# A change to a kernel

A Trainium2 kernel in raw Bass. Each change is traced through the code before it is run; then its result is given, and at the end why.

## The inputs

From the reference program:

~~~python
D_MODEL = 1024
BATCH = 1
SEQ = 512
DEPTH = 2
GRID_W = 64
CTX_LEN = 256
N_MIXERS = 2
N_ATTN_LAYERS = (DEPTH + N_MIXERS - 1) // N_MIXERS
N_RET_LAYERS = DEPTH // N_MIXERS
HEAD_DIM = 64
N_HEADS = D_MODEL // HEAD_DIM
N_KV_HEADS = N_HEADS // 4
GQA_GROUP = N_HEADS // N_KV_HEADS
WINDOW = 128
ATTN_BLOCK = 128
ATTN_PROJ = (N_HEADS + 2 * N_KV_HEADS) * HEAD_DIM
RET_HEADS = D_MODEL // 256
RET_QK_DIM = D_MODEL // RET_HEADS
RET_V_DIM = 2 * D_MODEL // RET_HEADS
RET_VWIDTH = 2 * D_MODEL
RET_CHUNK = 128
RET_PROJ = 2 * D_MODEL + 2 * RET_VWIDTH
D_FF = -(-8 * D_MODEL // (3 * 256)) * 256
ROPE_BASE = 10000.0
EPS = 1e-6
NEG_INF = -1e30
HY_WIDTH = D_MODEL // 4
HY_GROUPS = 4
ATT_WIDTH = D_MODEL // 2
ATT_HEADS = 4
ATT_HEAD_DIM = ATT_WIDTH // (2 * ATT_HEADS)
POOL_WINDOWS = (2, 4, 8, 16)
POOL_WIDTH = D_MODEL - HY_WIDTH - ATT_WIDTH
POOL_GROUP = POOL_WIDTH // len(POOL_WINDOWS)
IN_WIDTH = 3 * HY_WIDTH + 3 * ATT_WIDTH + POOL_WIDTH
ROPE_THETA = 500000.0
def setup_inputs(seed=0):
    out = dict(first_inputs(seed))
    for name, value in second_inputs(seed + 1).items():
        if name != "x":
            out[name + "_2"] = value
    return out
def setup_inputs(seed=0):
    import zlib
    import numpy as np
    out = dict(_drawn_inputs(seed))
    spreads = {}
    factors = {'norm1_g': 4.291,
     'norm2_g': 4.164,
     'attn_q_norm': 8.0,
     'attn_k_norm': 8.0,
     'attn_sink': 8.0,
     'ret_gn_g': 6.874,
     'hy_conv_b_2': 3.981,
     'hy_fb1_2': 5.807,
     'hy_freq1_2': 5.002,
     'hy_fb2_2': 4.341,
     'hy_freq2_2': 5.056,
     'att_lq1_2': 8.0,
     'att_lk1_2': 4.78,
     'att_lk2_2': 9.41,
     'att_subln_g_2': 3.531,
     'pool_b_2': 7.455,
     'pool_scale_2': 3.926,
     'moe_bgc_2': 5.582,
     'moe_bgf_2': 28.236,
     'ple_bg_2': 27.55,
     'att_lq2_2': 3.278}
    for name, (base, spread) in spreads.items():
        noise = np.random.default_rng([zlib.crc32(name.encode()), seed]).standard_normal(out[name].shape)
        drawn = base * np.exp(spread * noise) if base else spread * noise
        out[name] = jnp.asarray(drawn.astype(out[name].dtype))
    for name, factor in factors.items():
        out[name] = (out[name] * factor).astype(out[name].dtype)
    return out
~~~

## The kernel

This version passes the check below. Parts that the changes do not touch are left out, as marked.

~~~python
import math
from contextlib import ExitStack
import numpy as np
import concourse.bass as bass
from concourse import mybir
from concourse.alu_op_type import AluOpType as ALU
F32 = mybir.dt.float32
F32R = mybir.dt.float32r
ACT = mybir.ActivationFunctionType
AX = mybir.AxisListType
P = 128
D = 1024
S = 512
# ... lines 14 to 45 left out
def _plan():
    plan = [("att", 20), ("ff0", 66), ("ret", 64), ("ff1", 66)]
# ... lines 48 to 73 left out
        return NOTHING if self.e is None else self.e.matmul(o, w, x, start=first, stop=last)
# ... lines 75 to 101 left out
        return NOTHING if self.e is None else self.e.dma_start(o, i, cond=used)
# ... lines 103 to 105 left out
        return 0 if self.e is None else self.e.value_load(x, min_val=low, max_val=high)
# ... lines 107 to 126 left out
        self.aps, self.n, self.place, self.back, self.before = aps, 0, {}, {}, ()
# ... lines 128 to 142 left out
def build(nc, io, out):
    ctx = ExitStack()
    with ctx:
# ... lines 146 to 168 left out
        SCR = sb("SCR", [P, 9, 512])
# ... lines 170 to 385 left out
                            m.then_inc(*pe_done.done(key + (parts[i][0],), *([("unit", u)] if i == len(parts) - 1 else [])))
        def pe_outputs(pe, key, kt, parts, x, ready, order=None):
            order = order or range(kt)
            outs = [[take_bank(pe, key + (m, j), n) for j, _, n in parts] for m in range(2)]
            for m, k in [(m, k) for m in range(2) for k in range(kt - 1)] + [(0, kt - 1), (1, kt - 1)]:
                w = next_block(pe)
                for j, _, n in parts:
                    for count in ready(order[k], j):
                        pe.wait_ge(*count)
                xs = [x(order[k], j) for j, _, n in parts]
                for o, (hi, lo) in zip(outs[m], xs):
                    pe.matmul(o, w[0], hi, k == 0, False)
                    pe.matmul(o, w[0], lo, False, False)
                for i, (o, (hi, lo)) in enumerate(zip(outs[m], xs)):
                    events = [key + (m, parts[i][0])] if k == kt - 1 else []
                    events += left() if i == len(parts) - 1 else []
                    t = pe.matmul(o, w[1], hi, False, k == kt - 1)
                    if events:
                        t.then_inc(*pe_done.done(*events))
            for m in range(2, 8):
                pe_project(pe, key + (m,), kt, parts, lambda k, j: x(order[k], j))
        def three(pe, o, w, x, first, last, events=()):
            pe.matmul(o, w[0], x[0], first, False)
            pe.matmul(o, w[0], x[1], False, False)
            m = pe.matmul(o, w[1], x[0], False, last)
            if events:
                m.then_inc(*pe_done.done(*events))
        def h_pair(k, j):
            return HS[j].pair(k)
        def h_ready(s):
            return lambda k, j: [act_done.at(("hi", s, k, j)), (pool_done if k % 2 else dve_done).at(("lo", s, k, j))]
        def pe_tokens(pe, key, tl, us):
            j, c = (0, tl * P) if tl < 4 else (1, (tl - 4) * P)
            o = take_bank(pe, key)
            for k in range(8):
                w = [x.rearrange("p (k c) -> p k c", k=4)[:, k % 4, :] for x in us[k // 4]]
                three(pe, o[:, 0:256], HS[j].pair(k, c, P), w, k == 0, k == 7, [key] if k == 7 else ())
        sq_ring = ring([scr(4), scr(5), scr(6)])
        ACC = {0: scr(8), 1: scr(7, L)}
        def act_square(act, s, k, j, n, x, *counts):
            q = sq_ring.take(("sq", s, k, j))[:, 0:n]
            for count in (*sq_ring.empty(("sq", s, k, j)), *counts):
                act.wait_ge(*count)
            act.activation(q, x, ACT.Square).then_inc(*act_done.done(("sq", s, k, j)))
        def dve_add(dve, s, k, j, n):
            if k == 0:
                return
            a = ACC[j][:, 0:n]
            q = sq_ring.of(("sq", s, k, j))[:, 0:n]
            before = a if k > 1 else sq_ring.of(("sq", s, 0, j))[:, 0:n]
            dve.wait_ge(*act_done.at(("sq", s, k, j)))
            dve.wait_ge(*dve_done.now())
            dve.tensor_tensor(a, before, q, ALU.add).then_inc(*dve_done.done(("sum", s, k, j)))
            sq_ring.give(("sq", s, k, j), dve_done.now())
            if k == 1:
                sq_ring.give(("sq", s, 0, j), dve_done.now())
        def pe_mean(pe, s, j, n):
            o = take_bank(pe, ("mean", s, j), n)
            pe.wait_ge(*dve_done.at(("sum", s, 7, j)))
            pe.matmul(o, MEAN[1024][:, :], ACC[j][:, 0:n], True, True).then_inc(*pe_done.done(("mean", s, j)))
        h_ring = ring([scr(0), scr(1), scr(2), scr(3)])
        def act_root(act, s, j, n, eps):
            r = sq_ring.take(("rr", s, j))[:, 0:n]
            for count in sq_ring.empty(("rr", s, j)):
                act.wait_ge(*count)
            act.wait_ge(*pe_done.at(("mean", s, j)))
            act.activation(r, bank.of(("mean", s, j))[:, 0:n], ACT.Sqrt, bias=eps).then_inc(*act_done.done(("rr", s, j)))
            bank.give(("mean", s, j), act_done.now())
        def dve_root(dve, s, j, n):
            r = sq_ring.of(("rr", s, j))[:, 0:n]
            dve.wait_ge(*act_done.at(("rr", s, j)))
            dve.reciprocal(r, r).then_inc(*dve_done.done(("rr", s, j)))
            dve.wait_ge(*dve_done.now())
        def dve_norm(dve, s, k, j, n, A, B, *counts):
            h = h_ring.take(("h", s, k, j))[:, 0:n]
            for count in (*h_ring.empty(("h", s, k, j)), *counts):
                dve.wait_ge(*count)
            r = sq_ring.of(("rr", s, j))[:, 0:n]
            dve.scalar_tensor_tensor(h, XS[j][:, k, :], A[:, k:k + 1], r, ALU.mult, ALU.mult).then_inc(
                *dve_done.done(("h", s, k, j)))
# ... lines 466 to 473 stand in the diff
            dve.scalar_tensor_tensor(HS[j].lo[:, k, :], h, B[:, k:k + 1], HS[j].hf[:, k, :], ALU.add, ALU.subtract).then_inc(
                *dve_done.done(("lo", s, k, j)))
            h_ring.give(("h", s, k, j), dve_done.now())
        def act_norm(act, s, k, j, n, B):
            h = h_ring.of(("h", s, k, j))[:, 0:n]
            act.wait_ge(*dve_done.at(("h", s, k, j)))
            act.activation(HS[j].hi[:, k, :], h, ACT.Identity, bias=B[:, k:k + 1]).then_inc(*act_done.done(("hi", s, k, j)))
            if k % 2:
                act.wait_ge(*act_done.now())
                act.activation(h, h, ACT.Identity, bias=B[:, k:k + 1]).then_inc(*act_done.done(("hb", s, k, j)))
        def pool_norm(pool, s, k, j, n):
            if k % 2 == 0:
                return
            h = h_ring.of(("h", s, k, j))[:, 0:n]
            pool.wait_ge(*act_done.at(("hb", s, k, j)))
            pool.tensor_tensor(HS[j].lo[:, k, :], h, HS[j].hf[:, k, :], ALU.subtract).then_inc(
                *pool_done.done(("lo", s, k, j)))
            h_ring.give(("h", s, k, j), pool_done.now())
        def free_h(eng, s):
            eng.wait_ge(*pe_done.at(("h used", s)))
        def rms_pe(pe, s, parts):
            for j, _, n in parts:
                pe_mean(pe, s, j, n)
        def rms_groups(s, parts):
            return [[part] for part in parts] if s == "ret" else [parts]
        def rms_act(act, s, parts, B, before):
            for group in rms_groups(s, parts):
                for j, _, n in group:
                    act_root(act, s, j, n, EPS6)
                free_h(act, before)
                for k in range(8):
                    for j, _, n in group:
                        act_norm(act, s, k, j, n, B[:, 8 * j:8 * j + 8])
        def rms_dve(dve, s, parts, A, B, before):
            for group in rms_groups(s, parts):
                for j, _, n in group:
                    dve_root(dve, s, j, n)
                free_h(dve, before)
# ... lines 512 to 518 stand in the diff
                for k in range(8):
                    for j, _, n in group:
                        pool_norm(pool, s, k, j, n)
        def dve_residual(dve, s, m, parts, gate, before):
            for j, _, n in parts:
                dve.wait_ge(*pe_done.at((s, "out", m, j)))
                if before is not None:
                    dve.wait_ge(*dve_done.at(("x", before, j, m)))
                x = XS[j][:, m, :]
                dve.scalar_tensor_tensor(x, bank.of((s, "out", m, j))[:, 0:n], gate(j, m), x, ALU.mult, ALU.add).then_inc(
                    *dve_done.done(("x", s, j, m)))
                bank.give((s, "out", m, j), dve_done.now())
        RING = [BF[:, i * 1024:i * 1024 + 1024] for i in range(12)]
        RING1 = [BF[:, 2944 + i * 1024:3968 + i * 1024] for i in range(6)]
        CROW = BF[:, 9088:11136].rearrange("p (j k) -> p j k", j=2)
        DUMP = SCR[:, 4:6, :].rearrange("p a b -> p (a b)"), SCR[:, 6:8, :].rearrange("p a b -> p (a b)")
        ADA = [BF[:, 12288:12800], SM[:, 512:1024]]
        cact = sm(16)
        mods = [sm(96).rearrange("p (j m) -> p j m", j=2) for _ in range(2)]
        AB = [[(sm(16), sm(16)) for _ in range(2)] for _ in range(2)]
        def sp_ada(sp):
            load_unit(sp, 0)
            load_unit(sp, 1)
            for m in range(48):
                if m >= 12:
                    sp.wait_ge(*pe_done.at(("ada", m - 12)))
                sp.dma_start(RING[m % 12], io["ada0"][m]).then_inc(*ada_in[m % 12].done(("ada", m), by=16))
                if m in (16, 20, 24):
                    load_unit(sp, 2 + (m - 16) // 4)
        def sp_ada1(sp, m):
            sp.wait_ge(*(dve_done.at(("ada1", m - 6)) if m >= 6 else dve_done.at("attention over")))
            sp.dma_start(RING1[m % 6], io["ada1"][m]).then_inc(*ada_in[m % 6].done(("ada1", m), by=16))
        def pe_ada(pe):
            pe.wait_ge(*prm_in.at("all"))
            pe.wait_ge(*dve_done.at("constants"))
            pe.wait_ge(*act_done.at("cact"))
            for c in range(12):
                o = take_bank(pe, ("ada", c))
                for q in range(4):
                    r = 4 * c + q
                    pe.wait_ge(*ada_in[r % 12].at(("ada", r)))
                    u = RING[r % 12].rearrange("p (k c) -> p k c", k=2)
                    pe.matmul(o[0:2, :], cact[:, 4 * q:4 * q + 2], u[:, 0, :], q == 0, False)
                    pe.matmul(o[0:2, :], cact[:, 4 * q + 2:4 * q + 4], u[:, 1, :], False, q == 3).then_inc(
                        *pe_done.done(("ada", r)))
                if c:
                    pe_ada_turn(pe, c - 1)
                if c == 4:
                    rms_pe(pe, "att", XP)
                    pe_done.mark(("h used", "start"))
            pe_ada_turn(pe, 11)
        def pe_ada_turn(pe, c):
            o = take_bank(pe, ("adaT", c))
            pe.wait_ge(*act_done.at(("ada", c)))
            for q in range(4):
                t = pe.transpose(o[:, 2 * q:2 * q + 2], ADA[c % 2][0:2, q * P:q * P + P], IDT[0:2, 0:2])
            t.then_inc(*pe_done.done(("adaT", c)))
        def act_start(act):
            act.dma_start(PRM[:, :], io["prm"]).then_inc(*prm_in.done(by=16))
            act.dma_start(IDT[:, :], io["ident"]).then_inc(*prm_in.done("all", by=16))
            act.dma_start(XF[:, :], io["xt"]).then_inc(*x_in.done("x", by=16))
            act.wait_ge(*prm_in.at("all"))
            act.wait_ge(*dve_done.at("constants"))
            act.activation(cact, pc("cc", 0, 16), ACT.Silu).then_inc(*act_done.done("cact"))
            act.activation(IDR[:, :], IDT[:, :], ACT.Copy).then_inc(*act_done.done("idr"))
            for k in range(8):
                for j, _, n in XP:
                    act_square(act, "att", k, j, n, XS[j][:, k, :], x_in.at("x"))
            hi_upto(act, "start")
        def act_ada_row(act, c):
            act.wait_ge(*pe_done.at(("ada", 4 * c + 3)))
            if c >= 2:
                act.wait_ge(*pe_done.at(("adaT", c - 2)))
            act.activation(ADA[c % 2][0:2, :], bank.of(("ada", c))[0:2, :], ACT.Copy).then_inc(*act_done.done(("ada", c)))
            bank.give(("ada", c), act_done.now())
        def act_ada(act):
            act_start(act)
            for c in range(5):
                act_ada_row(act, c)
            for j, _, n in XP:
                act_root(act, "att", j, n, EPS6)
            B = AB[0][0][1]
            act.wait_ge(*dve_done.at(("AB", 0, 0)))
            todo = [(k, j, n) for j, _, n in XP for k in range(8)]
            for c in range(5, 12):
                for k, j, n in todo[3 * (c - 5):3 * (c - 4)]:
                    act_norm(act, "att", k, j, n, B[:, 8 * j:8 * j + 8])
                act_ada_row(act, c)
            act.wait_ge(*pe_done.at(("ada", 37)))
            act_constants(act, "c_l0", "c_a", 0, "c_l0")
        def dve_scales(dve, i, q, j):
            A, B = AB[i][q // 3]
            dve.scalar_tensor_tensor(A[:, 8 * j:8 * j + 8], mods[i][:, j, 8 * (q + 1):8 * (q + 2)], 1.0,
                                     pc("n2" if q else "n1", 8 * i, 8), ALU.add, ALU.mult).then_inc(*dve_done.done())
            dve.tensor_copy(B[:, 8 * j:8 * j + 8], mods[i][:, j, 8 * q:8 * q + 8]).then_inc(*dve_done.done(("AB", i, q)))
        def dve_ada(dve):
            dve.memset(EPS6, 1e-6).then_inc(*dve_done.done())
            dve.memset(EPS5, 1e-5).then_inc(*dve_done.done())
            dve.memset(ONE, 1.0).then_inc(*dve_done.done())
            for n in MEAN:
                dve.memset(MEAN[n][:, :], 1.0 / n).then_inc(*dve_done.done())
            dve.memset(BD64[:, :], 0.0).then_inc(*dve_done.done())
            dve.wait_ge(*dve_done.now())
            dve.memset(BD64[0:64, 0:64], 1.0 / 64).then_inc(*dve_done.done())
            dve.memset(BD64[64:128, 64:128], 1.0 / 64).then_inc(*dve_done.done("constants"))
            dve.wait_ge(*prm_in.at("all"))
            for k in range(8):
                for j, _, n in XP:
                    dve_add(dve, "att", k, j, n)
            def turned(c):
                dve.wait_ge(*pe_done.at(("adaT", c)))
                for j in range(2):
                    v = bank.of(("adaT", c))[:, 0:8].rearrange("p (m j) -> p j m", j=2)[:, j, :]
                    dve.tensor_tensor(mods[0][:, j, 4 * c:4 * c + 4], v, pc("ada_b", 4 * c, 4), ALU.add).then_inc(
                        *dve_done.done())
                bank.give(("adaT", c), dve_done.now())
            for c in range(4):
                turned(c)
            dve.wait_ge(*dve_done.now())
            dve_scales(dve, 0, 0, 0)
            dve_scales(dve, 0, 0, 1)
            dve.wait_ge(*dve_done.now())
            A, B = AB[0][0]
            for j, _, n in XP:
                dve_root(dve, "att", j, n)
            todo = [(k, j, n) for j, _, n in XP for k in range(8)]
            for c in range(4, 12):
                for k, j, n in todo[3 * max(c - 5, 0):3 * max(c - 4, 0)]:
                    dve_norm(dve, "att", k, j, n, A[:, 8 * j:8 * j + 8], B[:, 8 * j:8 * j + 8])
                    dve_norm_lo(dve, "att", k, j, n, B[:, 8 * j:8 * j + 8])
                turned(c)
            dve.wait_ge(*dve_done.now())
            dve_scales(dve, 0, 3, 0)
            dve_scales(dve, 0, 3, 1)
        def dve_ada1(dve, m):
            dve.wait_ge(*const_in["c_f"].at("crow"))
            dve.wait_ge(*act_done.at("crow"))
            dve.wait_ge(*ada_in[m % 6].at(("ada1", m)))
            for j in range(2 if m < 16 else 1):
                if m:
                    dve.wait_ge(*dve_done.at(("ada1", m - 1, min(j, 1 if m < 17 else 0))))
                dve.tensor_tensor_reduce(DUMP[j], RING1[m % 6], CROW[:, j, :], 1.0, 0.0, ALU.mult, ALU.add,
                                         mods[1][:, j, m:m + 1]).then_inc(*dve_done.done(("ada1", m), ("ada1", m, j)))
            if m == 47:
                dve.wait_ge(*dve_done.now())
                for j, n in ((0, 48), (1, 16)):
                    dve.tensor_tensor(mods[1][:, j, 0:n], mods[1][:, j, 0:n], pc("ada_b", 48, n), ALU.add).then_inc(
                        *dve_done.done())
                dve.wait_ge(*dve_done.now())
                dve_scales(dve, 1, 0, 0)
                dve_scales(dve, 1, 0, 1)
                dve_scales(dve, 1, 3, 0)
        def pool_ada(pool):
            lo_upto(pool, "pool", "start")
            for j, _, n in XP:
                for k in range(8):
                    pool_norm(pool, "att", k, j, n)
        COS, SIN = BF[:, 0:512], BF[:, 512:1024]
        MSK = BF[:, 1024:1280].rearrange("p (a b) -> p a b", a=2)
        MSR = BFR[:, 12800:13056].rearrange("p (a b) -> p a b", a=2)
        KHH, KLL = (BFR[:, a:a + 3072].rearrange("p (g t) -> p g t", g=4) for a in (1280, 4352))
        KHF = BFR[:, 1280:4352].bitcast(F32).rearrange("p (g t) -> p g t", g=4)
        VD = BF[:, 7424:9728].rearrange("p (a c) -> p a c", a=6)
        PTB = [BF[:, 9728 + 512 * i:10240 + 512 * i] for i in range(4)]
        DG = [BFR[:, 11776 + 512 * i:12288 + 512 * i] for i in range(2)]
        OP = [[Pair(a, 2, S), Pair(a + 2048, 2, L)] for a in (12288, 12288, 12288, 0)]
        QS = RT[:, 15360:18432].rearrange("p (h t) -> p h t", h=4)
        QF = RTF[:, 15360:18432].rearrange("p (h t) -> p h t", h=4)
        flat = SCR[:, :, :].rearrange("p a b -> p (a b)")
        ESD = [flat[:, 3072 + 512 * i:3584 + 512 * i] for i in range(2)]
        SV, REC = [flat[:, 4096 + 256 * i:4352 + 256 * i] for i in range(2)], BF[:, 1024:1280]
        SIDE = SM[:, 640:832]
        sinkp, sink8 = sm(16), sm(16)
        mx, arg, es = (SM[:, c:c + 24] for c in (864, 888, 912))
        dmax = SM[:, 840:864]
        dmaxr = SM[:, 840:864].bitcast(F32R)
        ONER = WG[:, 0, 0:P]
        HEADS = [("k", m) for m in range(2)] + [("q", m) for m in range(8)]
        def hn(i, role, j):
            if role == "q1":
                v = fin(i)
            else:
                c = 768 * int(role == "rr")
                v = BF[:, 9728 + c:10496 + c] if i in (1, 3) else flat[:, 1536 + c:2304 + c]
            return v[:, 0:S] if j == 0 else v[:, S:T_ALL]
        def hn_before(i):
            return {0: None, 1: None, 2: 0, 3: 1, 4: 2}.get(i, i - 1)
        def fin(i):
            if i in (2, 3):
                return BF[:, 9728 + 768 * i:10496 + 768 * i]
            return flat[:, 768 * (i % 2):768 * (i % 2) + 768]
        def pe_head(pe, key, outs=None):
            if outs is None:
                outs = [take_bank(pe, key + (j,), n) for j, _, n in XP]
            pe_project_to(pe, outs, key, 8, XP, h_pair, h_ready("att"))
        def pe_project_to(pe, outs, key, kt, parts, x, ready):
            for k in range(kt):
                w = next_block(pe)
                for j, _, n in parts:
                    for count in ready(k, j):
                        pe.wait_ge(*count)
                for o, (j, _, n) in zip(outs, parts):
                    hi, lo = x(k, j)
                    pe.matmul(o, w[0], hi, k == 0, False)
                    pe.matmul(o, w[0], lo, False, False)
                for i, (o, (j, _, n)) in enumerate(zip(outs, parts)):
                    hi, lo = x(k, j)
                    events = [key + (j,)] if k == kt - 1 else []
                    events += left() if i == len(parts) - 1 else []
                    t = pe.matmul(o, w[1], hi, False, k == kt - 1)
                    if events:
                        t.then_inc(*pe_done.done(*events))
        def head_bank(key, j):
# ... lines 732 to 738 left out
        def pe_head_mean(pe, key):
            i = HEADS.index(key)
            for j, _, n in XP:
                if i < 4:
                    take_bank(pe, ("hm", key, j), n)
                else:
# ... lines 745 to 748 left out
                    if i >= 6 and j == 0:
                        pe.wait_ge(*dve_done.at(("x", "att", i // 2 - 3, 1, 6)))
# ... lines 751 to 887 left out
        def pe_values(pe, g, t):
# ... lines 889 to 895 left out
            elif jt == 0 and blk == 1 and g:
                pe.wait_ge(*dve_done.at(("x", "att", g - 1, 0, OUT_EARLY[g - 1] - 2)))
# ... lines 898 to 902 left out
        def pe_att(pe):
# ... lines 904 to 942 left out
            pe_done.mark(("h used", "att"))
        def pe_next_head(pe, g, m):
            key = ("q", 2 * g + 2 + m)
            for j in range(2):
# ... lines 947 to 949 left out
                elif g:
                    pe.wait_ge(*dve_done.at(("x", "att", g - 1, j, 7)))
# ... lines 952 to 958 left out
        def pe_att_out(pe, g, m):
            a, b = out_banks(g, m)
            if (g, m) in OUT_LATE:
# ... lines 962 to 964 left out
                for j in range(2):
                    pe.wait_ge(*dve_done.at(("x", "att", *((2, j, 3) if n < 3 else (OUT_LATE[n - 3][0], j, OUT_LATE[n - 3][1])))))
# ... lines 967 to 973 left out
            else:
                for j in range(2):
                    pe.wait_ge(*dve_done.at(("x", "att", g, j, m - 2)))
            pe_project_to(pe, [PS[:, a, :], PS[:, b, 0:L]], ("att", "out", g, m), 2, XP, lambda k, j: OP[g][j].pair(k),
# ... lines 978 to 980 left out
        def act_att(act):
# ... lines 982 to 1010 left out
            for g in range(4):
                for blk in range(6):
                    act_sink(act, g, blk)
                    if g and blk == 3:
                        hi_upto(act, ("att", "out", g - 1, 3, 1))
                if 0 < g < 3:
                    hi_upto(act, ("att", "out", g - 1, 7, 1))
# ... lines 1018 to 1040 left out
            for g, m in OUT_LATE:
                hi_upto(act, ("att", "out", g, m, 1))
                for j, _, n in XP if g == 3 else ():
                    act_square(act, "ff0", m, j, n, XS[j][:, m, :], dve_done.at(("x", "att", 3, j, m)))
# ... lines 1045 to 1137 left out
        def dve_att_out(dve, g, m):
            for j, _, n in XP:
                key = ("att", "out", g, m, j)
                dve.wait_ge(*pe_done.at(key))
                if g:
                    dve.wait_ge(*dve_done.at(("x", "att", g - 1, j, m)))
                x = XS[j][:, m, :]
                dve.scalar_tensor_tensor(x, PS[:, out_banks(g, m)[j], 0:n], mods[0][:, j, 16 + m:17 + m], x, ALU.mult, ALU.add).then_inc(
                    *dve_done.done(("x", "att", g, j, m), ("x", "att", j, m)))
# ... lines 1147 to 1166 left out
        def pool_att(pool):
# ... lines 1168 to 1178 left out
            for g in range(4):
# ... lines 1180 to 1185 left out
                if g:
                    lo_upto(pool, "pool", ("att", "out", g - 1, OUT_EARLY[g - 1] - 1, 1))
# ... lines 1188 to 1203 left out
            for g, m in OUT_LATE:
                lo_upto(pool, "pool", ("att", "out", g, m, 1))
# ... lines 1206 to 1526 left out
            own()
            dve.tensor_tensor(e2, e2, e3, ALU.mult).then_inc(*dve_done.done())
            own()
            dve.tensor_tensor(e3, e2, e2, ALU.mult).then_inc(*dve_done.done())
            dve.memset(e4, 1.0 / 19).then_inc(*dve_done.done())
            for n in range(17, 0, -2):
                own()
                dve.tensor_tensor(e4, e4, e3, ALU.mult).then_inc(*dve_done.done())
                own()
                dve.tensor_scalar(e4, e4, 1.0 / n, None, ALU.add).then_inc(*dve_done.done())
            own()
            dve.tensor_tensor(e4, e4, e2, ALU.mult).then_inc(*dve_done.done())
            dve.tensor_scalar(lg, dl, 0.0, None, ALU.min).then_inc(*dve_done.done())
            own()
            dve.scalar_tensor_tensor(lg, e4, -2.0, lg, ALU.mult, ALU.add).then_inc(*dve_done.done())
            own()
            dve.tensor_scalar(lgL, lg[:, 0:4], float(L), None, ALU.mult).then_inc(*dve_done.done())
            dve.tensor_scalar(lgS, lg[:, 4:8], float(S), None, ALU.mult).then_inc(*dve_done.done())
            dve.tensor_scalar(nlb, lg[:, 4:8], -1.0, None, ALU.mult).then_inc(*dve_done.done())
            own()
            dve.wait_ge(*const_in["c_a"].at("c_l1"))
        def pool_ret(pool):
            rms_pool(pool, "ret", XP, "ff0")
            for h in range(4):
                for isk, m in ret_qk():
                    key = ("rqk", h, isk, m, 0)
                    lo_upto(pool, "pool", key)
                    s1, s2 = turn_ring.of(key)
                    pool.wait_ge(*dve_done.at(key))
                    if h:
                        pool.wait_ge(*pe_done.at(("rs", h - 1, 5)))
                    pool.tensor_tensor((kR if isk else qR)[:, m, 0:S], s1, s2, ALU.add).then_inc(*pool_done.done(key))
                    turn_ring.give(key, pool_done.now())
                for half in range(2):
                    for tl in range(6):
                        lo_upto(pool, "pool", ("rv", h, half, tl))
                    if half == 0:
                        pool.wait_ge(*act_done.at(("M1", h)))
                        pool.tensor_tensor(M1[:, 384:512], M1[:, 384:512], IDT[:, :], ALU.add).then_inc(*pool_done.done())
                        pool.wait_ge(*act_done.at(("CY", h)))
                        pool.tensor_tensor(CX, CX, CY, ALU.add).then_inc(*pool_done.done(("M2", h)))
                lo_upto(pool, "pool", ("rg", h, 1, 0))
                for e in range(4):
                    if e == 2:
                        lo_upto(pool, "pool", ("rg", h, 2, 0))
                    pool.wait_ge(*act_done.at(("ry", h, e)))
                    if h:
                        pool.wait_ge(*pe_done.at(("y used", h - 1)))
                    pool.tensor_tensor(YP.lo[:, e, :], OS[e], YP.hf[:, e, :], ALU.subtract).then_inc(
                        *pool_done.done(("ry", h, e)))
                lo_upto(pool, "pool", ("rg", h, 3, 0))
                for m in range(8):
                    lo_upto(pool, "pool", ("ret", "out", h, m, 0))
        X = XS[0]
        def pe_layer_norm(pe, s):
            o = take_bank(pe, ("mu", s))
            pe.wait_ge(*dve_done.at(("sum", s, 7, 0)))
            pe.matmul(o, MEAN[1024][:, :], ACC[0], True, True).then_inc(*pe_done.done(("mu", s)))
            pe_variance(pe, s)
        def pe_variance(pe, s):
            o = take_bank(pe, ("mean", s, 0))
            for k in range(8):
                pe.wait_ge(*act_done.at(("sq", s, k, 0)))
                events = [("mean", s, 0)] if k == 7 else []
                pe.matmul(o, MEAN[1024][:, :], sq_ring.of(("sq", s, k, 0)), k == 0, k == 7).then_inc(*pe_done.done(*events))
                sq_ring.give(("sq", s, k, 0), pe_done.now())
        def act_layer_norm(act, s, b, before):
            for k in range(8):
                act_square(act, s, k, 0, S, X[:, k, :], dve_done.at(("c", s, k)))
            act_root(act, s, 0, S, EPS5)
            free_h(act, before)
            for k in range(8):
                act_norm(act, s, k, 0, S, b)
        def dve_layer_norm(dve, s, g, b, before):
            dve.wait_ge(*pe_done.at(("mu", s)))
            dve.wait_ge(*dve_done.now())
            for k in range(8):
                dve.tensor_tensor(X[:, k, :], X[:, k, :], bank.of(("mu", s)), ALU.subtract).then_inc(*dve_done.done(("c", s, k)))
            bank.give(("mu", s), dve_done.now())
            dve_root(dve, s, 0, S)
# ... lines 1607 to 1613 stand in the diff
                pool_norm(pool, s, k, 0, S)
        def ln_parts(name, i):
            a = 8 * i if name != "ln0" else 0
            return pc(name + "g", a, 8), pc(name + "b", a, 8)
        def h_stage(i):
            return "ln0" if i == 0 else ("ln2", 0)
        COS2, SIN2 = BF[:, 0:512], BF[:, 512:1024]
        ICN = BF[:, 1024:2048].rearrange("p (a t) -> p a t", a=2)
        ALT = BF[:, 2048:2049]
        pw, lq, wg = BF[:, 2056:2312], BF[:, 2312:2568], BF[:, 2568:2728]
        VK = BF[:, 2728:6824].rearrange("p (a b c) -> p a b c", a=4, b=2)
        q2 = BF[:, 6824:8872].rearrange("p (a t) -> p a t", a=4)
        k2 = BF[:, 8872:10920].rearrange("p (a t) -> p a t", a=4)
        vv = BF[:, 10920:12968].rearrange("p (a t) -> p a t", a=4)
        WIN = BF[:, 6824:8872].rearrange("p (a t) -> p a t", a=4)
        ZT = BF[0:33, 8872:9384]
        fws = BF[0:33, 9384:9448], BF[0:64, 9448:9512]
        fw3 = BF[0:64, 9512:10024]
        uflat = XF[:, 0:3096]
        uh = uflat.rearrange("p (a t) -> p a t", a=6)
        YF = XF[:, 0:2048].rearrange("p (a c) -> p a c", a=8)
        x0 = XF[:, 3096:4120].rearrange("p (a t) -> p a t", a=2)
        vT = XF[:, 4120:5144].rearrange("p (a t) -> p a t", a=2)
        Y2 = Pair(8192, 8, S)
        rn, la, subg = SM[:, 488:490], SM[:, 490:494], SM[:, 494:495]
        nlam = la[:, 3:4]
        mx2, nm2, ss2, rs2 = (SM[:, 496 + 4 * k:500 + 4 * k] for k in range(4))
        vn = SM[:, 512:1024]
        HID = [(scr(0)[0:64, :], scr(1)[0:64, :]), (scr(2)[0:64, :], scr(3)[0:64, :])]
        FILT, FSQ = [scr(4), scr(6)], [scr(5), scr(7)]
        ROT = [(scr(0), scr(1)), (scr(2), scr(3))]
        CONV = scr(8)
        POOLED = [(scr(4), scr(5), scr(6)), (scr(7), scr(8), scr(4))]
        FTV, FTT = [scr(5), scr(7)], [scr(1), scr(3)]
        HYO = [scr(6), scr(4)]
        AT2, ON, ORR = [scr(5), scr(7)], [scr(4), scr(6)], scr(8)
        AR = [VK[:, k, c, :] for k in range(4) for c in range(2)]
        PB = [uflat[:, 512 * k:512 * k + 512] for k in range(6)]
        def qk_table():
            table, n = {}, 0
            for it in range(19):
                if it < 16:
                    m = max(n, 16 * max(it // 4 - 1, 0))
                    table[("before", it)], n = (n, m), m
                    m = max(n, min(n + (2 if it else 0), 32))
                    table[("after", it)], n = (n, m), m
                if it >= 6 and it % 4 == 2:
                    for j in range(4):
                        m = max(n, min(n + 4, 32))
                        table[("turn", (it - 6) // 4, j)], n = (n, m), m
            return table
        QK = qk_table()
        def qk_tiles(place):
            a, b = QK[place]
            return [2 + x // 2 + 4 * (x % 2) for x in range(a // 8, b // 8)]
        def rot_set(m):
            return ROT[int(m >= 4)]
        def pe_mix(pe, i):
            pe.wait_ge(*const_in["c_f"].at(("c_f", i)))
            pe.wait_ge(*const_in["c_a"].at(("c_2", i)))
            pe_hidden(pe, i, 0, ZT)
            pe_project_pair(pe, [("u", i, 0), ("u", i, 1)], XO, h_ready(h_stage(i)))
            pe_hidden(pe, i, 1, HID[0][1])
            for m in range(2, 6):
                pe_project(pe, ("u", i, m), 8, XO, h_pair)
                if m == 2:
                    take_bank(pe, ("fsum", i))
                pe_filter(pe, i, m - 2)
            for c in range(2):
                pe_project(pe, ("pu", i, c), 8, XO, h_pair)
            for m in (0, 4):
                pe_project(pe, ("qk", i, m), 8, XO, h_pair)
            for half in range(2):
                us = [next_unit(pe), next_unit(pe)]
                for tl in range(4):
                    pe_tokens(pe, ("vt2", i, half, tl), tl, us)
                pe_done.mark(("unit", W.u - 1))
                pe_done.mark(("unit", W.u))
            for c in range(2):
                for k in range(4):
# ... lines 1694 to 2010 left out
                    for m in qk_tiles(("before", it)):
# ... lines 2012 to 2020 left out
                    for m in qk_tiles(("after", it)):
# ... lines 2022 to 2096 left out
        def dve_pooling(dve, i, c):
            A, B = uflat[:, 0:528], uflat[:, 528:1056]
# ... lines 2099 to 2103 left out
            dve.memset(B, 0.0).then_inc(*dve_done.done())
# ... lines 2105 to 2110 left out
            dve.tensor_tensor(B[:, a0:a0 + 513], A[:, a0 - 1:a0 + 512], A[:, a0:a0 + 513], ALU.add).then_inc(*dve_done.done())
            own()
            if c == 0:
                dve.tensor_copy(R[0:64, :], B[0:64, a0:a0 + 512]).then_inc(*dve_done.done())
            dve.tensor_tensor(A[:, a0 - 1:a0 + 514], B[:, a0 - 2:a0 + 513], B[:, a0:a0 + 515], ALU.add).then_inc(
# ... lines 2116 to 2119 left out
            else:
                dve.tensor_tensor(B[:, a0 - 3:a0 + 516], A[:, a0 - 5:a0 + 514], A[:, a0 - 1:a0 + 518], ALU.add).then_inc(
                    *dve_done.done())
                own()
                dve.tensor_copy(R[0:64, :], B[0:64, a0:a0 + 512]).then_inc(*dve_done.done())
                dve.tensor_tensor(R[64:128, :], B[64:128, a0 - 4:a0 + 508], B[64:128, a0 + 4:a0 + 516], ALU.add).then_inc(
# ... lines 2126 to 2668 left out
        def act_program(act):
# ... lines 2670 to 2673 left out
            act_ff(act, "ff0", 0, XP, "att", "ret", True)
# ... lines 2675 to 2689 left out
        def dve_program(dve):
# ... lines 2691 to 2693 left out
            dve_ff(dve, "ff0", 0, XP, "att", "att", "ret", True)
# ... lines 2695 to 2708 left out
        def pool_program(pool):
            pool_ada(pool)
            pool_att(pool)
            pool_ff(pool, "ff0", 0, XP, "att")
# ... lines 2713 to 2735 left out
        for _ in range(2):
# ... lines 2737 to 2838 left out
def layouts(a):
# ... lines 2840 to 2866 left out
    g["att"] = _units(cat([_mk(qkv[:, 1024:1280]), _mk(qkv[:, 0:256]), _km(qkv[:, 1280:1536]),
# ... lines 2868 to 2923 left out
~~~

## The check

Each version is built for the chip and then run in the instruction-level simulator with its race detector on. The run must end, and the outputs must be finite and agree with the reference within bounds. A version can fail by a data race, a semaphore race, a deadlock, NaN or inf, wrong values, a read of memory that it has not written, or a refusal by the build. The simulator fills memory that was never written with NaN and refuses most reads of bytes that still belong to an earlier tile.

## Change 1, to the kernel above

~~~diff
--- before.py
+++ after.py
@@ -466,8 +466,6 @@
             if k == 7:
                 sq_ring.give(("rr", s, j), dve_done.now())
         def dve_norm_lo(dve, s, k, j, n, B):
-            if k % 2:
-                return
             h = h_ring.of(("h", s, k, j))[:, 0:n]
             dve.wait_ge(*dve_done.at(("h", s, k, j)))
             dve.wait_ge(*act_done.at(("hi", s, k, j)))
@@ -512,7 +510,8 @@
                 for k in range(8):
                     for j, _, n in group:
                         dve_norm(dve, s, k, j, n, A[:, 8 * j:8 * j + 8], B[:, 8 * j:8 * j + 8])
-                        dve_norm_lo(dve, s, k, j, n, B[:, 8 * j:8 * j + 8])
+                    for j, _, n in group if k % 2 else ():
+                        dve_norm_lo(dve, s, k - 1, j, n, B[:, 8 * j:8 * j + 8])
         def rms_pool(pool, s, parts, before):
             free_h(pool, before)
             for group in rms_groups(s, parts):
@@ -1607,7 +1606,8 @@
             free_h(dve, before)
             for k in range(8):
                 dve_norm(dve, s, k, 0, S, g, b)
-                dve_norm_lo(dve, s, k, 0, S, b)
+                if k % 2:
+                    dve_norm_lo(dve, s, k - 1, 0, S, b)
         def pool_layer_norm(pool, s, before):
             free_h(pool, before)
             for k in range(8):
~~~

### Trace

1. The hunks, in order.
 - Hunk 1, `dve_norm_lo`: the guard `if k % 2: return` goes. The function touches the `h_ring` slots (scr 0 to 3), `HS[j].lo`, `HS[j].hf`, `dve_done` and the ring's give.
 - Hunk 2, `rms_dve`: the low-part call moves after the group's `dve_norm` calls. It runs only on odd k, with index k-1.
 - Hunk 3, `dve_layer_norm`: the same shift for j = 0.

2. Hunk 2 by hand, with a group of two parts. The ring has four slots.
 - k=0 takes slots 0 and 1. k=1 takes slots 2 and 3, then `dve_norm_lo(0, j)` runs for both parts and gives slots 0 and 1.
 - k=2 takes slots 0 and 1, already given by this same engine. k=3 takes slots 2 and 3, given by `pool_norm` for k=1.
 - k=7 ends with lo(6), so even indices 0, 2, 4 and 6 are all covered.

 Could DVE stall in k=1 before lo(0) has freed a slot? No: four slots hold both k=0 and k=1. ACT needs only `("h", s, k, j)` for its `hi`, and those norms are already issued. The stall question closes at `h_ring = ring([scr(0), scr(1), scr(2), scr(3)])`.

3. Hunk 2 with single-part groups (`"ret"`): two slots are live per pair, so the margin is larger. Each group also ends after k=7, with no low part carried over into the next.

4. Hunk 3: k=0 and k=1 take slots 0 and 1, then lo(0). k=2 and k=3 take slots 2 and 3, then lo(2). k=4 reuses the slot of k=0, already given. k=7 emits lo(6). Odd low parts stay with `pool_norm(pool, s, k, 0, S)`. This place holds.

5. Hunk 1: who else calls `dve_norm_lo`? `dve_ada` does, unchanged: `dve_norm_lo(dve, "att", k, j, n, B[:, 8 * j:8 * j + 8])` for every item of `todo = [(k, j, n) for j, _, n in XP for k in range(8)]`. It has no parity test.
 - c=4: the slice is `todo[0:0]`, empty.
 - c=5: `todo[0:3]` is k = 0, 1, 2 at j=0. The call for k=1 used to return at once and now emits an instruction.
 - c=7: `todo[6:9]` is k = 6, 7 at j=0 and k=0 at j=1, so k=7 is emitted.
 - c=10: `todo[15:18]` is the last item, k=7 at j=1.

 All eight odd pairs of stage `"att"` gain a DVE instruction.

6. What orders that new instruction at k=1, j=0? DVE waits for `("h", "att", 1, 0)` and `("hi", "att", 1, 0)`, then reads `h` and `HS[0].hf[:, 1, :]` and writes `HS[0].lo[:, 1, :]`. ACT in `act_norm` writes hi, and for odd k runs `act.wait_ge(*act_done.now())` followed by `act.activation(h, h, ACT.Identity, bias=...)`, which overwrites the same `h` in place. ACT's second activation waits only for its own first one. DVE's read waits only for that same hi event. Neither waits for the other, so both can start from the same increment. The read and the write of slot `h` are unordered.

7. Does Pool still produce the same low part? `pool_ada` calls `pool_norm(pool, "att", k, j, n)` for all k, and odd k passes its guard. It waits for `("hb", s, k, j)` and writes `HS[j].lo[:, k, :]` on `pool_done`. DVE writes the same bytes. Pool has no wait on DVE's low part, nor DVE on Pool's. This is a second unordered pair, write against write. `h_ready` makes PE wait only for Pool's low-part event at odd k, not for DVE's.

8. The slot is also given twice, once at `dve_done.now()` and once at `pool_done.now()`. The body of `give` is left out, so whether it refuses a second give or keeps the last one is not shown. No verdict rests on it.

9. Could a hang come before the race? DVE at k=1 waits for ACT's hi of k=1, which needs only `("h", "att", 1, 0)`, already issued, plus ACT's earlier rows. ACT's row c=5 follows its three norms. DVE's `turned(4)` precedes its c=5 norms and needs no later row. No cycle appears in the printed lines.

10. Values: if ACT's overwrite lands first, DVE adds B twice. That is a consequence of the unordered pair in step 6. The engines are independent queues and the Trainium skill says unsynchronised access to one memory is a hazard. Both unordered pairs exist on every schedule, from the opening norm of `"att"`. The shifted calls in hunks 2 and 3 are sound; the unguarded caller `dve_ada` is the fault. The forecast is a data race on `h` between DVE and ACT, with the double write of `HS.lo` next.

Verdict before the run: it fails with a data race (chance of passing: 3 in 100).

### Result

The version failed with a data race.

~~~text
RaceCondition: Single-core race (core 0)
WRITE(SCR) without proper synchronization with prior op READ(SCR) which is DVE instruction #43, but this WRITE is only synchronized with DVE instructions through #42.
Prior Instruction I-23645 : DVE TensorScalarPtr wait:S[s_act]>=30 out=[dt.float32r@RT_set+4608:[[18432, 128], [1, 512]]] in=[dt.float32@SCR_set+512:[[4608, 128], [1, 512]], dt.float32@SM_set+228:[[1100, 128], [1, 1]], dt.float32@RT_set+512:[[18432, 128], [1, 512]]] op0=AluOpType.add reverse0=False op1=AluOpType.subtract reverse1=False apply_transpose=False is_tensor_scalar_addr=False is_scalar_tensor_tensor=True is_tensor_tensor_scan=False negate_second_output=False  update:S[s_dve]++1
Current Instruction I-2684 : ACT Activation wait:S[s_act]>=30 out=[dt.float32@SCR_set+512:[[4608, 128], [1, 512]]] in=[dt.float32@SCR_set+512:[[4608, 128], [1, 512]], dt.float32@SM_set+228:[[1100, 128], [1, 1]], 1, 0] func=ActivationFunctionType.Identity  update:S[s_act]++1
~~~

## Why change 1 failed

Another version passed the same check. Against the failing version:

~~~diff
--- before.py
+++ after.py
@@ -644,7 +644,8 @@
             for c in range(4, 12):
                 for k, j, n in todo[3 * max(c - 5, 0):3 * max(c - 4, 0)]:
                     dve_norm(dve, "att", k, j, n, A[:, 8 * j:8 * j + 8], B[:, 8 * j:8 * j + 8])
-                    dve_norm_lo(dve, "att", k, j, n, B[:, 8 * j:8 * j + 8])
+                    if k % 2:
+                        dve_norm_lo(dve, "att", k - 1, j, n, B[:, 8 * j:8 * j + 8])
                 turned(c)
             dve.wait_ge(*dve_done.now())
             dve_scales(dve, 0, 3, 0)
~~~

Change 1 removes `if k % 2: return` from `dve_norm_lo`, but `dve_ada` still calls it for every item of `todo`. At k=1, j=0, DVE reads `h` in SCR_set+512 and writes the low part at RT_set+4608, after waiting for `("hi", "att", 1, 0)`. ACT for odd k waits with `act.wait_ge(*act_done.now())` for that same event and then rewrites `h` in place. Both printed instructions wait for `S[s_act]>=30`, and ACT is synchronised with DVE only through #42, while the read is #43. So nothing orders the read against the overwrite.

The deciding rule comes from the code and the message: two engines' accesses to one slot, one of them a write, need a wait between them, and a common earlier event is none.

In the passing kernel the early return kept DVE away from the low parts of odd k. The repair's `if k % 2:` with `k - 1` calls the function for even indices only, as the other two callers already do. It is a cure: odd k is left to `pool_norm`, which waits for `("hb", s, k, j)`.

A chip could be harmed too (not run): the skill's overview calls unsynchronised access to the same memory a real hazard, and if ACT's write lands first DVE adds B twice.

The trace in hindsight. Step 6 decided it, after step 5 found the caller left unshifted: the named pair is exactly its k=1, j=0 read of `h` against ACT's in-place activation. The slices of step 5 recount correctly: `todo[0:3]`, `todo[6:9]`, and one item from `todo[15:18]`, eight odd pairs in all. The second fault of step 7, DVE and Pool both writing `HS[j].lo` at odd k, follows from the code but the message does not name it (not run); the passing version does not have it, since DVE no longer writes the low part at odd k. The double give of step 8 also goes there; its effect rested on a left-out body and stays unknown. The pass also bears out steps 2 to 4 on the shifted calls, as far as the simulator goes.

To carry over. When a guard is moved out of a helper into its callers, list every caller and check that each one got the guard; for one that did not, compare what the newly issued instruction waits for with the event after which another engine overwrites its input.
